# A change to a kernel

A Trainium2 kernel in raw Bass for eight cores. Each change is traced through the code before it is run; then its result is given, and at the end why.

## The reference

~~~python
import jax, jax.numpy as jnp
from jax import lax
import numpy as np
D_MODEL = 1024
BATCH = 4
SEQ = 8192
DEPTH = 2
CHUNK = 64
Q_BLOCK = 128
FOX_HEADS = 8
FOX_HEAD_DIM = 64
FOX_WIDTH = FOX_HEADS * FOX_HEAD_DIM
CONV_WIDTH = 512
CONV_K = 3
EVEN_IN = 3 * FOX_WIDTH + FOX_HEADS + 3 * CONV_WIDTH
EVEN_MIX = FOX_WIDTH + CONV_WIDTH
GMLP_BLOCK = 128
GMLP_GROUPS = 8
GMLP_WIDTH = D_MODEL
GMLP_GROUP_DIM = GMLP_WIDTH // GMLP_GROUPS
FFN_HIDDEN = -(-8 * D_MODEL // (3 * 256)) * 256
ALPHA = (2.0 * DEPTH) ** 0.25
BETA = (8.0 * DEPTH) ** -0.25
N_EVEN = (DEPTH + 1) // 2
N_ODD = DEPTH // 2
LN_EPS = 1e-5
kernel_name = "fox_shortconv_gmlp_deepnorm_trunk"
def layer_norm(x, g, b):
    xf = x.astype(jnp.float32)
    mu = jnp.mean(xf, axis=-1, keepdims=True)
    var = jnp.mean(jnp.square(xf - mu), axis=-1, keepdims=True)
    return ((xf - mu) * lax.rsqrt(var + LN_EPS) * g + b).astype(x.dtype)
def forgetting_attention(q, k, v, log_f):
    bsz, s_len, h, dh = q.shape
    nb = s_len // Q_BLOCK
    c = jnp.cumsum(log_f, axis=1).transpose(0, 2, 1)
    kh = k.transpose(0, 2, 1, 3)
    vh = v.transpose(0, 2, 1, 3)
    qb = q.reshape(bsz, nb, Q_BLOCK, h, dh).transpose(1, 0, 3, 2, 4)
    cb = c.reshape(bsz, h, nb, Q_BLOCK).transpose(2, 0, 1, 3)
    pos = jnp.arange(s_len)
    posb = pos.reshape(nb, Q_BLOCK)
    scale = dh ** -0.5
    def block(args):
        q_blk, c_blk, p_blk = args
        s = jnp.einsum('bhqd,bhkd->bhqk', q_blk, kh,
                       preferred_element_type=jnp.float32) * scale
        s = s + c_blk[..., :, None] - c[..., None, :]
        s = jnp.where(p_blk[:, None] >= pos[None, :], s, -jnp.inf)
        p = jax.nn.softmax(s, axis=-1)
        return jnp.einsum('bhqk,bhkd->bhqd', p.astype(vh.dtype), vh)
    o = lax.map(block, (qb, cb, posb))
    return o.transpose(1, 0, 3, 2, 4).reshape(bsz, s_len, h * dh)
def short_conv_mixer(h, b_gate, c_gate, conv_w):
    s_len = h.shape[1]
    z = c_gate * h
    zp = jnp.pad(z, ((0, 0), (CONV_K - 1, 0), (0, 0)))
    y = conv_w[0] * zp[:, 0:s_len]
    for i in range(1, CONV_K):
        y = y + conv_w[i] * zp[:, i:i + s_len]
    return b_gate * y
def fox_conv_mixer(x, w_in, b_f, conv_w, w_out):
    bsz, s_len, _ = x.shape
    proj = x @ w_in
    cuts = np.cumsum([FOX_WIDTH, FOX_WIDTH, FOX_WIDTH, FOX_HEADS, CONV_WIDTH, CONV_WIDTH]).tolist()
    q, k, v, f_logit, b_gate, c_gate, h = jnp.split(proj, cuts, axis=-1)
    log_f = jax.nn.log_sigmoid((f_logit + b_f).astype(jnp.float32))
    heads = (bsz, s_len, FOX_HEADS, FOX_HEAD_DIM)
    attn = forgetting_attention(q.reshape(heads), k.reshape(heads), v.reshape(heads), log_f)
    conv = short_conv_mixer(h, b_gate, c_gate, conv_w)
    return jnp.concatenate([attn.astype(x.dtype), conv], axis=-1) @ w_out
def gmlp_mixer(x, w_in, v_ln_g, v_ln_b, w_s, b_s, w_out):
    bsz, s_len, _ = x.shape
    uv = jax.nn.gelu(x @ w_in, approximate=False)
    u, v = jnp.split(uv, 2, axis=-1)
    v = layer_norm(v, v_ln_g, v_ln_b)
    nc = s_len // GMLP_BLOCK
    vb = v.reshape(bsz, nc, GMLP_BLOCK, GMLP_GROUPS, GMLP_GROUP_DIM)
    chunk_id = jnp.arange(GMLP_BLOCK) // CHUNK
    mask = chunk_id[None, :] <= chunk_id[:, None]
    w = jnp.where(mask[None], w_s, jnp.zeros((), w_s.dtype))
    s = jnp.einsum('gij,bcjgd->bcigd', w, vb) + b_s.T[None, None, :, :, None]
    return (u * s.reshape(bsz, s_len, GMLP_WIDTH)) @ w_out
def swiglu(x, w_in, w_out):
    gate, up = jnp.split(x @ w_in, 2, axis=-1)
    return (jax.nn.silu(gate) * up) @ w_out
def setup_inputs(seed: int = 0) -> dict:
    key = jax.random.key(seed)
    ks = jax.random.split(key, 20)
    nrm = jax.random.normal
    f32 = jnp.float32
    return {
        "x": nrm(ks[0], (BATCH, SEQ, D_MODEL), f32),
        "even_w_in": nrm(ks[1], (N_EVEN, D_MODEL, EVEN_IN), f32) * D_MODEL ** -0.5,
        "even_b_f": jax.random.uniform(ks[2], (N_EVEN, FOX_HEADS), f32, 1.0, 5.0),
        "even_conv_w": nrm(ks[3], (N_EVEN, CONV_K, CONV_WIDTH), f32) * CONV_K ** -0.5,
        "even_w_out": nrm(ks[4], (N_EVEN, EVEN_MIX, D_MODEL), f32) * (EVEN_MIX ** -0.5 * BETA),
        "odd_w_in": nrm(ks[5], (N_ODD, D_MODEL, 2 * GMLP_WIDTH), f32) * D_MODEL ** -0.5,
        "odd_v_ln_g": 1.0 + 0.1 * nrm(ks[6], (N_ODD, GMLP_WIDTH), f32),
        "odd_v_ln_b": 0.1 * nrm(ks[7], (N_ODD, GMLP_WIDTH), f32),
        "odd_w_s": nrm(ks[8], (N_ODD, GMLP_GROUPS, GMLP_BLOCK, GMLP_BLOCK), f32) * GMLP_BLOCK ** -0.5,
        "odd_b_s": 1.0 + 0.1 * nrm(ks[9], (N_ODD, GMLP_GROUPS, GMLP_BLOCK), f32),
        "odd_w_out": nrm(ks[10], (N_ODD, GMLP_WIDTH, D_MODEL), f32) * (GMLP_WIDTH ** -0.5 * BETA),
        "mix_ln_g": 1.0 + 0.1 * nrm(ks[11], (DEPTH, D_MODEL), f32),
        "mix_ln_b": 0.1 * nrm(ks[12], (DEPTH, D_MODEL), f32),
        "ffn_w_in": nrm(ks[13], (DEPTH, D_MODEL, 2 * FFN_HIDDEN), f32) * D_MODEL ** -0.5,
        "ffn_w_out": nrm(ks[14], (DEPTH, FFN_HIDDEN, D_MODEL), f32) * (FFN_HIDDEN ** -0.5 * BETA),
        "ffn_ln_g": 1.0 + 0.1 * nrm(ks[15], (DEPTH, D_MODEL), f32),
        "ffn_ln_b": 0.1 * nrm(ks[16], (DEPTH, D_MODEL), f32),
    }
def reference(x, even_w_in, even_b_f, even_conv_w, even_w_out, odd_w_in, odd_v_ln_g,
              odd_v_ln_b, odd_w_s, odd_b_s, odd_w_out, mix_ln_g, mix_ln_b, ffn_w_in,
              ffn_w_out, ffn_ln_g, ffn_ln_b):
    for layer in range(DEPTH):
        i = layer // 2
        if layer % 2 == 0:
            m = fox_conv_mixer(x, even_w_in[i], even_b_f[i], even_conv_w[i], even_w_out[i])
        else:
            m = gmlp_mixer(x, odd_w_in[i], odd_v_ln_g[i], odd_v_ln_b[i], odd_w_s[i],
                           odd_b_s[i], odd_w_out[i])
        x = layer_norm(ALPHA * x + m, mix_ln_g[layer], mix_ln_b[layer])
        x = layer_norm(ALPHA * x + swiglu(x, ffn_w_in[layer], ffn_w_out[layer]),
                       ffn_ln_g[layer], ffn_ln_b[layer])
    return x
~~~

## The kernel

This version passes the check below. Parts that the changes do not touch are left out, as marked.

~~~python
import numpy as np
from contextlib import ExitStack
import concourse.bass as bass
import concourse.mybir as mybir
from concourse.bass_utils import run_bass_kernel_spmd
F32 = mybir.dt.float32
BF16 = mybir.dt.bfloat16
AF = mybir.ActivationFunctionType
ALU = mybir.AluOpType
D = 1024
KC = 8
SEQ = 8192
# ... lines 13 to 23 left out
class Tile:
    def __init__(self, S, ap, lo, hi, name):
# ... lines 26 to 31 left out
        S.tiles.append(self)
    def k(self, *sub):
        return ('T', self.id) + sub
# ... lines 35 to 38 left out
class Sched:
# ... lines 40 to 46 left out
    def claim(self, key, deps):
        t = self.tiles[key[1]]
        t.keys.add(key)
        for o in self.tiles:
            if o is t or o.hi <= t.lo or o.lo >= t.hi or not o.keys:
                continue
            o.dead = True
            for k in o.keys:
                w = self.last_writer.get(k)
                if w is not None:
# ... lines 57 to 63 left out
    def add(self, eng, fns, reads=(), writes=(), dkey=None):
# ... lines 65 to 69 left out
        op.is_dma = dkey is not None
# ... lines 71 to 86 left out
        for k in writes:
# ... lines 88 to 90 left out
            if w is not None:
# ... lines 92 to 98 left out
        deps.pop(id(op), None)
        op.deps = list(deps.values())
        for r in reads:
            rd = self.readers.setdefault(r, {'eng': {}, 'dma': []})
            if op.is_dma:
                rd['dma'].append(op)
# ... lines 105 to 110 left out
        self.ops[eng].append(op)
        return op
    def emit(self, stack):
# ... lines 114 to 137 left out
        def run_engine(e, eng):
            waited = {}
            for op in self.ops[e]:
# ... lines 141 to 161 left out
                if (not op.is_dma) and op.sig is not None:
# ... lines 163 to 189 left out
def build():
# ... lines 191 to 230 left out
    with st:
        arena = st.enter_context(nc.sbuf_tensor("arena", [128, AW], F32))
        bpairs = [st.enter_context(nc.psum_tensor(f"bpair{i}", [128, 1024], F32)) for i in range(4)]
        banks = [bpairs[i // 2][:, (i % 2) * 512:(i % 2 + 1) * 512] for i in range(8)]
        S = Sched(nc)
        rot = {'n': 0, 'set': list(range(8))}
        def nb():
# ... lines 238 to 255 left out
        lnscr = [dict(st=C.t(12, 'st', 2), mv=C.t(2, 'mv', 2), ve=C.t(1, 've', 2), rs=C.t(1, 'rs', 2), nb=C.t(1, 'nb', 2)) for _ in range(8)]
# ... lines 257 to 267 left out
        A = Area(XT0, XT0 + 4 * 2048)
# ... lines 269 to 274 left out
        A = Area(R0, R0 + 14848)
# ... lines 276 to 282 left out
        A = Area(R0 + 14848, AW)
# ... lines 284 to 301 left out
        A = Area(R0 + 14848, R0 + 29696)
# ... lines 303 to 307 left out
        RB = R0
        W1s = [[Tile(S, arena, RB + 32256 + i * 1024, RB + 32256 + (i + 1) * 1024, 'W1r') for i in range(3)] for _ in range(2)]
        gbv = Tile(S, arena, RB + 34304, RB + 35328, 'gbv')
        def ffn_areas():
            A = Area(RB, RB + 11264)
            W2 = [A.t(512, 'W2') for _ in range(NJ)]
            A = Area(RB + 11264, RB + 16896)
            aTt = [A.t(2816, 'aTt') for _ in range(2)]
            A = Area(RB + 16896, RB + 24064)
# ... lines 317 to 319 left out
            A = Area(RB + 29696, RB + 32256)
# ... lines 321 to 325 left out
        A = Area(RB, RB + 16896)
# ... lines 327 to 330 left out
        vs = [A.t(1024, 'vs') for _ in range(3)]
        wsT = A.t(512, 'wsT')
        xb3 = [A.t(512, 'xb3') for _ in range(2)]
        vln = [Tile(S, arena, RB + 22016 + i * 512, RB + 22016 + (i + 1) * 512, 'vln') for i in range(4)]
# ... lines 335 to 340 left out
        def w_load(tl, src, dk, after=()):
# ... lines 342 to 345 left out
        def xo_load(t, after=()):
# ... lines 347 to 389 left out
        def group(lhs, rhs, reads, rows=128):
            for k0 in range(0, KC, CH):
                yield CH
                if k0 == 0:
                    bk, bkk = nb()
# ... lines 395 to 438 left out
        def q_groups(t):
# ... lines 440 to 443 left out
            for hp in range(4):
                bk, bkk = yield from group(lambda kc: Wq[kc].b[:, hp * 128:(hp + 1) * 128], lambda kc: x3[:, kc, :], xk + [w.k() for w in Wq])
                for o in range(2):
                    S.add('dve', lambda e, bk=bk, o=o, hp=hp: e.tensor_scalar(out=q3[0:64, 2 * hp + o, :], in0=bk[o * 64:(o + 1) * 64, :], scalar1=0.125, scalar2=None, op0=ALU.mult),
# ... lines 448 to 452 left out
        def gates_a(t):
            f, c = f64[t % 2], cs[t % 2]
            S.add('act', lambda e: e.activation(out=f.f[0:64, :], in_=f.f[0:64, :], func=AF.Exp, scale=-1.0), reads=[f.k()], writes=[f.k()])
            S.add('act', lambda e: e.activation(out=f.f[0:64, :], in_=f.f[0:64, :], func=AF.Ln, bias=1.0, scale=1.0), reads=[f.k()], writes=[f.k()])
            S.add('dve', lambda e: e.tensor_tensor_scan(out=c.f[0:64, :], data0=onesf.f[0:64, :], data1=f.f[0:64, :], initial=0.0, op0=ALU.mult, op1=ALU.add),
                  reads=[f.k(), onesf.k()], writes=[c.k()])
        def gates_b(t):
            c, kp, qp = cs[t % 2], kparts[t % 2], qparts[t % 2]
            o3 = ordm.f[0:64, :].rearrange("p (m q) -> p m q", m=2)
            bk, bkk = nb()
# ... lines 463 to 471 left out
            S.add('dve', lambda e: e.tensor_scalar(out=q3[0:64, :, :], in0=k3[0:64, :, :], scalar1=-1.0, scalar2=None, op0=ALU.mult), reads=[kp.k(r) for r in range(3)], writes=[qp.k()])
# ... lines 473 to 480 left out
        def proj(t):
            if t == 0:
                x3 = XO[0].b3(8, 512)
                kb = [nb() for _ in range(4)]
                vb = [nb() for _ in range(4)]
# ... lines 486 to 494 left out
            elif t == 1:
# ... lines 496 to 524 left out
        def drain(n):
            while deferred and n > 0:
                deferred.pop(0)[1]()
                n -= 1
        def drain_tag(tag):
            while any(d[0] == tag for d in deferred):
                deferred.pop(0)[1]()
        def halo():
            for cc in range(4):
                for (off_, nm) in ((512, 'c'), (1024, 'h')):
                    yield 1
                    bx, bxk = nb()
# ... lines 537 to 540 left out
                    else:
                        S.add('dve', lambda e, bx=bx, cc=cc: e.tensor_tensor(out=zhalo.f3(4, 64)[:, cc, :], in0=bx[:, 0:64], in1=chl.f[:, 0:64], op=ALU.mult),
                              reads=[bxk, chl.k()], writes=[zhalo.k(cc)])
        def conv(t, ccs=(0, 1, 2, 3), hooks=None):
            x3, xk = src_of(t, 0)
            wk = [w.k() for w in Wbch]
            cs_ = cst[t % 2]
            for cc in ccs:
# ... lines 549 to 563 left out
                S.add('dve', lambda e, bh=bh, z3=z3, i=i: e.tensor_tensor(out=z3[:, :, 2:130], in0=bh.rearrange("p (b t) -> p b t", b=4),
                                                                          in1=ctm[i].f.rearrange("p (b t) -> p b t", b=4), op=ALU.mult),
# ... lines 566 to 568 left out
                def tap0(cc=cc, i=i, y3=y3, z3=z3, zk=zk):
                    S.add('dve', lambda e: e.tensor_scalar(out=y3, in0=z3[:, :, 0:128], scalar1=cw.f[:, cc * 3:cc * 3 + 1], scalar2=None, op0=ALU.mult), reads=zk, writes=[ytm[i].k()])
                def tap(kk, cc=cc, i=i, y3=y3, z3=z3, zk=zk):
                    S.add('dve', lambda e: e.scalar_tensor_tensor(out=y3, in0=z3[:, :, kk:kk + 128], scalar=cw.f[:, cc * 3 + kk:cc * 3 + kk + 1], in1=y3, op0=ALU.mult, op1=ALU.add),
                          reads=zk + [ytm[i].k()], writes=[ytm[i].k()])
                def gate(cc=cc, i=i):
                    S.add('dve', lambda e: e.tensor_tensor(out=cs_.b3(4, 512)[:, cc, :], in0=btm[i].f, in1=ytm[i].f, op=ALU.mult), reads=[btm[i].k(), ytm[i].k()], writes=[cs_.k(cc)])
                    if cc == 3:
                        S.add('sp', lambda e: e.dma_start(out=mixT_s[512:1024, t * 512:(t + 1) * 512].rearrange("(c p) t -> p c t", p=128), in_=cs_.b3(4, 512)),
                              reads=[cs_.k(c) for c in range(4)], writes=[('mixc', t)], dkey=('cst', t % 2))
                for fn in (tap0, lambda tap=tap: tap(1), lambda tap=tap: tap(2), gate):
                    deferred.append((tag, fn))
            if ccs[-1] == 3 and t + 4 < 8:
                xo_load(t + 4)
        def stats(z, zk, step=0, sc=None):
            if step < 2:
                sc = lnscr[ln_ctr[0] % 8]
                ln_ctr[0] += 1
            stt, mv, ve, rs = sc['st'], sc['mv'], sc['ve'], sc['rs']
            if step < 2:
                S.add('dve', lambda e: e.bn_stats(out=stt.f[:, 0:6], in_=z[:, 0:512]), reads=[zk], writes=[stt.k(0)])
            if step == 1:
                return sc
            S.add('dve', lambda e: e.bn_stats(out=stt.f[:, 6:12], in_=z[:, 512:1024]), reads=[zk], writes=[stt.k(1)])
            S.add('dve', lambda e: e.bn_aggr(out=mv.f[:, 0:2], in_=stt.f[:, 0:12]), reads=[stt.k(0), stt.k(1)], writes=[mv.k()])
            S.add('dve', lambda e: e.tensor_scalar(out=ve.f[:, 0:1], in0=mv.f[:, 1:2], scalar1=EPS, scalar2=None, op0=ALU.add), reads=[mv.k()], writes=[ve.k()])
            S.add('pool', lambda e: e.tensor_tensor(out=rs.f[:, 0:1], in0=ve.f[:, 0:1], in1=mhalf.f[:, 0:1], op=ALU.pow), reads=[ve.k(), mhalf.k()], writes=[rs.k()])
            return sc
        class LNOut:
            def __init__(self, Z, xb, gb, res_s, res_key, out_s, out_key, XTd, lag):
# ... lines 599 to 601 left out
                self.pend = []
                self.stores = []
                self.nl = 0
            def load(self):
                g = self.nl
                if g >= 32:
                    return
                self.nl += 1
                z = self.Z[g % len(self.Z)]
                rk = [] if self.res_key is None else [(self.res_key, g)]
                S.add('sp', lambda e: e.dma_start(out=z.f, in_=self.res_s[g * 128:(g + 1) * 128, :]), reads=rk, writes=[z.k()], dkey=('Zl', z.lo))
            def half(self, g, hf, bk, bkk):
                z = self.Z[g % len(self.Z)]
                S.add('dve', lambda e: e.scalar_tensor_tensor(out=z.f[:, hf * 512:(hf + 1) * 512], in0=z.f[:, hf * 512:(hf + 1) * 512], scalar=ALPHA, in1=bk,
                                                              op0=ALU.mult, op1=ALU.add), reads=[bkk, z.k()], writes=[z.k()])
            def post(self, g):
                for p in self.pieces(g):
                    p()
            def pieces(self, g):
                z = self.Z[g % len(self.Z)]
                sc = {}
                return [lambda: sc.update(stats(z.f, z.k(), 1)), lambda: stats(z.f, z.k(), 2, sc), lambda: self.gain(g, z, sc['mv']), lambda: self.bias(g, z, sc['rs'])]
            def gain(self, g, z, mv):
                S.add('dve', lambda e: e.scalar_tensor_tensor(out=z.f, in0=z.f, scalar=mv.f[:, 0:1], in1=self.gb[0].f, op0=ALU.subtract, op1=ALU.mult),
                      reads=[z.k(), mv.k(), self.gb[0].k()], writes=[z.k()])
            def bias(self, g, z, rs):
                S.add('dve', lambda e: e.scalar_tensor_tensor(out=z.f, in0=z.f, scalar=rs.f[:, 0:1], in1=self.gb[1].f, op0=ALU.mult, op1=ALU.add),
                      reads=[z.k(), rs.k(), self.gb[1].k()], writes=[z.k()])
                self.stores.append(g)
                if self.XTd is not None:
                    xb = self.xb[g % len(self.xb)]
                    S.add('pool', lambda e: e.tensor_copy(out=xb.b, in_=z.f), reads=[z.k()], writes=[xb.k()])
                    self.pend.append(g)
            def store(self):
                if self.stores:
                    g = self.stores.pop(0)
                    z = self.Z[g % len(self.Z)]
                    S.add('sp', lambda e: e.dma_start(out=self.out_s[g * 128:(g + 1) * 128, :], in_=z.f), reads=[z.k()], writes=[(self.out_key, g)], dkey=('Zs', z.lo))
            def transpose(self):
                g = self.pend.pop(0)
                t, b = g // 4, g % 4
                xb = self.xb[g % len(self.xb)]
                dst = self.XTd[t]
                S.add('sp', lambda e: e.dma_start_transpose(dst.b3(8, 512)[:, :, b * 128:(b + 1) * 128], xb.b), reads=[xb.k()], writes=[dst.k(b)], dkey=('xT', xb.lo))
            def tick(self):
                if len(self.pend) > self.lag:
                    self.transpose()
            def flush(self):
                while self.stores:
                    self.store()
                while self.pend:
# ... lines 653 to 665 left out
        def out_start():
# ... lines 667 to 669 left out
            ln1.load()
# ... lines 671 to 673 left out
        def out_block(g):
# ... lines 675 to 677 left out
            ln1.load()
# ... lines 679 to 683 left out
            p = ln1.pieces(g)
            for fn in p[:3] + [lambda: (p[3](), ln1.store())]:
                deferred.append((('ln', g % 3), fn))
# ... lines 687 to 732 left out
        def o_finish(qt, h):
# ... lines 734 to 744 left out
            def fin():
                S.add('dve', lambda e: e.tensor_tensor(out=os_[lo:lo + 64, h // 2, :], in0=o.f[lo:lo + 64, :], in1=rc.f[lo:lo + 64, :], op=ALU.mult),
# ... lines 747 to 750 left out
            for i in range(4):
                deferred.append((tag, lambda i=i: rec(i)))
            deferred.append((tag, fin))
        def pv(k):
# ... lines 755 to 762 left out
            for ab in range(2):
                j = ab * 4 + i
                fns.append(mm(bo[:, c0:512], vseg[sl].b3(8, 128)[:, j, :], pT[k % 3].b3(2, 512)[:, ab, c0:512], first and ab == 0, last and ab == 1))
# ... lines 766 to 768 left out
        def logits(idx):
# ... lines 770 to 781 left out
            for ab in range(2):
                fns.append(mm(bp[:, ab * 512 + c0:(ab + 1) * 512], kseg[sl].b[0:70, (ab * 4 + i) * 128:(ab * 4 + i + 1) * 128],
                              q3[0:70, h, c0:512], True, not diag))
                if diag:
                    fns.append(mm(bp[:, ab * 512 + c0:ab * 512 + c0 + 128], identb.b, maskb.b[:, ab * 128:(ab + 1) * 128], False, True))
# ... lines 787 to 797 left out
        for ph in range(7):
# ... lines 799 to 802 left out
            for _ in range(phase_steps[ph]):
# ... lines 804 to 811 left out
                else:
                    ending = at_edge(k, False)
                    while not done and (grp['open'] if ending else bal > 0):
                        r = next(fil, None)
                        if r is None:
# ... lines 817 to 831 left out
        def ffn_in(L, X, F, tail, hook):
            ctr = [0, 0]
            held = [None]
            def unit(j, t):
# ... lines 836 to 839 left out
                bg, bgk = nb()
                bu, buk = nb()
# ... lines 842 to 852 left out
                S.add('dve', lambda e: e.tensor_tensor(out=at.b[:, hf * 512:(hf + 1) * 512], in0=bu, in1=sgt.b, op=ALU.mult),
# ... lines 854 to 857 left out
                elif hf == 1:
# ... lines 859 to 864 left out
                        for jj in ([2] if j == 1 else [3, 4] if j == 2 else [j + 2]):
                            if jj < NJ:
                                w1_load(L, jj)
                    hook(j)
                if (j, t) in tail:
                    tail[(j, t)]()
                unit(j, t)
        def w2_loads(L, F):
            return [lambda k=k: S.add('pool', lambda e: e.dma_start(out=F['W2'][k].b, in_=ffn_w2[L, k * 128:(k + 1) * 128, :]),
                                      writes=[F['W2'][k].k()], dkey=('w2', k % 4)) for k in range(NJ)]
        JS = 18
        def a_load(F, tt_, part):
            sl = tt_ % 2
            lo, hi = (0, JS) if part == 0 else (JS, NJ)
            a3 = F['aTt'][sl].b3(NJ, 256)
            S.add('sp', lambda e: e.dma_start(out=a3[:, lo:hi, :], in_=aT_s[lo * 128:hi * 128, tt_ * 256:(tt_ + 1) * 256].rearrange("(k p) t -> p k t", p=128)),
                  reads=[('aT', j, tt_ // 2) for j in range(lo, hi)], writes=[F['aTt'][sl].k(part)], dkey=('aTt', sl, part))
        def ffn_out(F, ln, hook):
            for tt_ in range(16):
                if tt_ + 1 < 16 and tt_ >= 1:
                    a_load(F, tt_ + 1, 0)
                    a_load(F, tt_ + 1, 1)
                at = F['aTt'][tt_ % 2]
                a3 = at.b3(NJ, 256)
                def part(bk, bkk, b, hf, p):
                    lo, hi = ((0, JS), (JS, NJ))[p]
                    S.add('pe', [mm(bk, a3[:, c, b * 128:(b + 1) * 128], F['W2'][c].b[:, hf * 512:(hf + 1) * 512], c == 0, c == NJ - 1) for c in range(lo, hi)],
                          reads=[at.k(p)] + [F['W2'][c].k() for c in range(lo, hi)], writes=[bkk])
                held = {}
                if tt_ == 0:
                    for p in range(2):
                        for b in range(2):
                            for hf in range(2):
                                if p == 0:
                                    held[b, hf] = nb()
                                part(*held[b, hf], b, hf, p)
                for b in range(2):
                    g = 2 * tt_ + b
                    hook(g)
                    ln.store()
                    ln.load()
                    for hf in range(2):
                        if tt_ == 0:
                            bk, bkk = held[b, hf]
                        else:
                            bk, bkk = nb()
                            part(bk, bkk, b, hf, 0)
                            part(bk, bkk, b, hf, 1)
                        ln.half(g, hf, bk, bkk)
                    ln.post(g)
                    ln.tick()
        def ffn_hooks(L, F, g_row, b_row, ln, extra):
            todo = w2_loads(L, F)
            def hook(j):
                for _ in range(2):
                    if todo and j >= 1:
                        todo.pop(0)()
                if j == 12:
                    load_gb(F['gb'], g_row, b_row, ('gbf', L))
                if j >= 13 and extra:
                    extra.pop(0)()
                if j == 20:
                    ln.load()
                    ln.load()
                    a_load(F, 0, 0)
                if j == 21:
                    a_load(F, 1, 0)
            return hook
        ln2 = LNOut(F0['Z'], F0['xb'], F0['gb'], x1_s, 'x1', x2_s, 'x2', X2, 1)
        wuv_todo = [lambda k=k: S.add('pool', lambda e: e.dma_start(out=Wuv[k].b, in_=w_in1[k * 128:(k + 1) * 128, :]),
                                      writes=[Wuv[k].k()], dkey=('wuv', k % 4)) for k in range(8)]
        early = wuv_todo[0:5]
        late = wuv_todo[5:]
        def last_out(g):
            run(out_block(g))
            drain(99)
        tail0 = {jt: (lambda i=i: last_out(28 + i)) for i, jt in enumerate([(0, 4), (0, 5), (0, 6), (1, 0)])}
        tail0.update({(1, 3): ln1.transpose, (1, 5): ln1.transpose})
        ffn_in(0, X1, F0, tail0, ffn_hooks(0, F0, ffn_g[0:1, :], ffn_b[0:1, :], ln2, early))
        assert not ln1.pend and not ln1.stores
# ... lines 945 to 951 stand in the diff
                ld(wsTf.k(), wsTf.f, wsT_d, 'c20')
                ld(rows.k('v'), rows.f[0:1, :], vln_b, 'c21')
                ld(rows.k('s'), rows.f[32:33, :], b_s, 'c22')
        ffn_out(F0, ln2, hook_c1)
        ln2.store()
        for k in range(8):
            w_load(Wo1[k], w_out1[k * 128:(k + 1) * 128, :], ('wo', k % 4))
        load_gb(gb1, mix_g[1:2, :], mix_b[1:2, :], 'gb1')
        def spatial_consts():
            S.add('dve', lambda e: e.tensor_copy(out=wsT.b, in_=wsTf.f), reads=[wsTf.k()], writes=[wsT.k()])
            S.add('dve', lambda e: e.memset(wsT.b3(8, 128)[64:128, :, 0:64], 0.0), reads=[wsT.k()], writes=[wsT.k()])
            S.add('dve', lambda e: e.memset(bL.f, 0.0), writes=[bL.k()] + [bL.k(r) for r in range(6)])
            S.add('dve', lambda e: e.memset(bR.f, 0.0), writes=[bR.k()] + [bR.k(r) for r in range(6)])
            hi_, lo_, rh, rl = parts
            S.add('dve', lambda e: e.memset(hi_.b[64:65, :], 1.0), writes=[hi_.k('1')])
            def split(p, src, sk, hi_, lo_, sl, key):
                S.add('dve', lambda e: e.tensor_copy(out=hi_.b[p:p + 1, sl], in_=src), reads=[sk], writes=[hi_.k(key)])
                S.add('dve', lambda e: e.tensor_tensor(out=lo_.b[p:p + 1, sl], in0=src, in1=hi_.b[p:p + 1, sl], op=ALU.subtract), reads=[sk, hi_.k(key)], writes=[lo_.k(key)])
            split(0, rows.f[0:1, :], rows.k('v'), hi_, lo_, slice(0, D), 'v')
            split(32, rows.f[32:33, :], rows.k('s'), hi_, lo_, slice(0, D), 's')
            for hf in range(2):
                bk, bkk = nb()
                S.add('pe', [mm(bk, onesb.b, wsT.b[:, hf * 512:(hf + 1) * 512], True, True)], reads=[onesb.k(), wsT.k()], writes=[bkk])
                split(0, bk[0:1, :], bkk, rh, rl, slice(hf * 512, (hf + 1) * 512), hf)
            for i, (tl, r, src, p, ks) in enumerate(((bL, 4, hi_, 64, '1'), (bL, 5, hi_, 64, '1'), (bL, 0, hi_, 0, 'v'), (bL, 1, hi_, 0, 'v'), (bL, 2, lo_, 0, 'v'), (bL, 3, lo_, 0, 'v'), (bR, 4, hi_, 32, 's'), (bR, 5, lo_, 32, 's'),
                                                     (bR, 0, rh, 0, (0, 1)), (bR, 1, rl, 0, (0, 1)), (bR, 2, rh, 0, (0, 1)), (bR, 3, rl, 0, (0, 1)))):
# ... lines 978 to 989 stand in the diff
                    bk, bkk = nb()
                    S.add('pe', [mm(bk, x3[:, kc, b * 128:(b + 1) * 128], Wuv[kc].b[:, 1024 + hf * 512:1024 + (hf + 1) * 512], kc == 0, kc == 7) for kc in range(KC)],
                          reads=[X2[t].k(b)] + [w.k() for w in Wuv], writes=[bkk])
# ... lines 993 to 1016 stand in the diff
                    bk, bkk = nb()
                    fns = []
                    for q in range(4):
                        g = hf * 4 + q
                        fns.append(mm(bk[:, q * 128:(q + 1) * 128], bL.b[:, g * 128:(g + 1) * 128], bR.b[:, g * 128:(g + 1) * 128], True, False))
                        fns.append(mm(bk[:, q * 128:(q + 1) * 128], vln[b].b[:, g * 128:(g + 1) * 128], wsT.b3(8, 128)[:, g, :], False, True))
                    S.add('pe', fns, reads=[vln[b].k(), wsT.k()] + [x.k(r) for x in (bL, bR) for r in range(6)], writes=[bkk])
                    S.add('dve', lambda e, bk=bk, hf=hf, b=b: e.tensor_tensor(out=g3[:, hf * 4:(hf + 1) * 4, b * 128:(b + 1) * 128],
# ... lines 1025 to 1063 stand in the diff
        a_load(F1, 1, 1)
        ffn_out(F1, ln4, lambda g: None)
        ln4.flush()
        S.emit(st)
    return nc
def make_in_maps(inputs):
    f = lambda a: np.ascontiguousarray(np.asarray(a, dtype=np.float32))
    x = f(inputs["x"])
    shared = {
        "w_in0": f(inputs["even_w_in"][0]),
        "b_f": f(inputs["even_b_f"][0]).reshape(8, 1),
        "cwl": f(np.asarray(inputs["even_conv_w"][0]).reshape(3, 4, 128).transpose(2, 1, 0).reshape(128, 12)),
        "w_out0": f(inputs["even_w_out"][0]),
        "w_in1": f(inputs["odd_w_in"][0]),
        "vln_g": f(inputs["odd_v_ln_g"][0]).reshape(1, D),
        "vln_b": f(inputs["odd_v_ln_b"][0]).reshape(1, D),
        "wsT": f(np.asarray(inputs["odd_w_s"][0]).transpose(2, 0, 1).reshape(128, 1024)),
        "b_s": f(inputs["odd_b_s"][0]).reshape(1, D),
        "w_out1": f(inputs["odd_w_out"][0]),
        "mix_g": f(inputs["mix_ln_g"]), "mix_b": f(inputs["mix_ln_b"]),
        "ffn_w1": f(np.asarray(inputs["ffn_w_in"]).reshape(2, 8, 128, 2, NJ, 128).transpose(0, 4, 2, 1, 3, 5).reshape(2, NJ, 128, 8, 256)), "ffn_w2": f(inputs["ffn_w_out"]),
        "ffn_g": f(inputs["ffn_ln_g"]), "ffn_b": f(inputs["ffn_ln_b"]),
    }
    shared["eyed"] = np.eye(128, dtype=np.float32)
    pp = np.arange(64)
    head, oth, blk = pp // 8, (pp % 8) // 4, pp % 4
    same = head[:, None] == head[None, :]
    s_idx = np.arange(128)[:, None]
    t_idx = np.arange(128)[None, :]
    tri = np.where(s_idx <= t_idx, 0.0, NEG).astype(np.float32)
    full0 = np.zeros((128, 128), np.float32)
    fulln = np.full((128, 128), NEG, np.float32)
    in_maps = []
    for c in range(8):
        b, par = c // 2, c % 2
        xb = x[b]
        blocks = xb.reshape(64, 128, D)
        own = np.ascontiguousarray(blocks[par::2]).reshape(NOWN, D)
        other = np.ascontiguousarray(blocks[1 - par::2]).reshape(NOWN, D)
        halo = np.zeros((32, 2, D), np.float32)
        for i in range(32):
            g = 2 * i + par
            if g > 0:
                halo[i] = xb[g * 128 - 2:g * 128]
        order = 2 * blk + np.where(oth == 0, par, 1 - par)
        ordm = np.stack([same & (order[:, None] < order[None, :]), same]).astype(np.float32)
        pack = lambda a: np.ascontiguousarray(a.T.reshape(8, 128, 8, 512).transpose(2, 1, 0, 3))
        mask = np.concatenate([tri, fulln if par == 0 else full0], axis=1)
        m = dict(shared)
        m.update({"xTown": pack(own), "xToth": pack(other), "xown": own,
                  "xhaloT": np.ascontiguousarray(halo.reshape(64, D).T), "maskd": np.ascontiguousarray(mask), "ordd": ordm})
        in_maps.append(m)
    return in_maps
_NC = None
def kernel(**inputs):
    global _NC
    if _NC is None:
        _NC = build()
    in_maps = make_in_maps(inputs)
    res = run_bass_kernel_spmd(_NC, in_maps, core_ids=list(range(8)))
    outf = np.empty((4, 64, 128, D), np.float32)
    for c in range(8):
        b, par = c // 2, c % 2
        outf[b, par::2] = np.asarray(res.results[c]["out"]).reshape(32, 128, D)
    return outf.reshape(4, SEQ, D)
~~~

## The check

Each version is built for the chip and then run in the instruction-level simulator with its race detector on. The run must end, and the outputs must be finite and agree with the reference within bounds. A version can fail by a data race, a semaphore race, a deadlock, NaN or inf, wrong values, a read of memory that it has not written, or a refusal by the build. The simulator fills memory that was never written with NaN and refuses most reads of bytes that still belong to an earlier tile.

## Change 1, to the kernel above

~~~diff
--- before.py
+++ after.py
@@ -945,7 +945,7 @@
         a_load(F0, 0, 1)
         a_load(F0, 1, 1)
         def hook_c1(g):
-            if g >= 2 and late:
+            if g >= 6 and late:
                 late.pop(0)()
             if g == 16:
                 ld(gbv.k(), gbv.f, vln_g[0:1, :].broadcast_to([128, D]), 'gbv')
@@ -978,12 +978,35 @@
                 S.add('sp', lambda e, tl=tl, r=r, src=src, p=p: e.dma_start(out=tl.b[r:r + 1, :], in_=src.b[p:p + 1, :]),
                       reads=[src.k(x) for x in ks], writes=[tl.k(r)], dkey=('row', i))
         ln3 = LNOut(F0['Z'], F0['xb'] + xb3, gb1, x2_s, 'x2', x3_s, 'x3', X3, 3)
-        ln3.load()
-        ln3.load()
+        for _ in range(4):
+            ln3.load()
         u3 = uT.f3(8, 512)
         g3 = gst.b3(8, 512)
+        held3 = []
+        def fin_a(g):
+            p = ln3.pieces(g)
+            for fn in p[:3]:
+                fn()
+            held3.append(p[3])
+        def fin_b():
+            held3.pop(0)()
+            ln3.store()
+            ln3.load()
+            if len(ln3.pend) > 1:
+                ln3.transpose()
+        def v_norm_a(b):
+            v = vs[b % 3]
+            return (b, v, stats(v.f, v.k()))
+        def v_norm_b(b, v, sc):
+            mv, rs, nbt = sc['mv'], sc['rs'], sc['nb']
+            S.add('dve', lambda e: e.tensor_scalar(out=nbt.f[:, 0:1], in0=mv.f[:, 0:1], scalar1=-1.0, scalar2=rs.f[:, 0:1], op0=ALU.mult, op1=ALU.mult),
+                  reads=[mv.k(), rs.k()], writes=[nbt.k()])
+            S.add('act', lambda e: e.activation(out=v.f, in_=v.f, func=AF.Identity, bias=nbt.f[:, 0:1], scale=rs.f[:, 0:1]),
+                  reads=[v.k(), rs.k(), nbt.k()], writes=[v.k()])
+            S.add('pool', lambda e: e.tensor_tensor(out=vln[b].b, in0=v.f, in1=gbv.f, op=ALU.mult), reads=[v.k(), gbv.k()], writes=[vln[b].k()])
         def g_v(t):
             x3 = X2[t].b3(8, 512)
+            g0 = 4 * (t - 2)
             for b in range(4):
                 v = vs[b % 3]
                 for hf in range(2):
@@ -993,24 +1016,29 @@
                     S.add('act', lambda e, bk=bk, hf=hf, v=v: e.activation(out=v.f[:, hf * 512:(hf + 1) * 512], in_=bk, func=AF.Gelu), reads=[bkk], writes=[v.k()])
                 if ln2.pend and b == 2:
                     ln2.transpose()
-                sc = stats(v.f, v.k())
-                mv, rs, nbt = sc['mv'], sc['rs'], sc['nb']
-                S.add('dve', lambda e, mv=mv, rs=rs, nbt=nbt: e.tensor_scalar(out=nbt.f[:, 0:1], in0=mv.f[:, 0:1], scalar1=-1.0, scalar2=rs.f[:, 0:1], op0=ALU.mult, op1=ALU.mult),
-                      reads=[mv.k(), rs.k()], writes=[nbt.k()])
-                S.add('act', lambda e, v=v, rs=rs, nbt=nbt: e.activation(out=v.f, in_=v.f, func=AF.Identity, bias=nbt.f[:, 0:1], scale=rs.f[:, 0:1]),
-                      reads=[v.k(), rs.k(), nbt.k()], writes=[v.k()])
-                S.add('pool', lambda e, v=v, b=b: e.tensor_tensor(out=vln[b].b, in0=v.f, in1=gbv.f, op=ALU.mult), reads=[v.k(), gbv.k()], writes=[vln[b].k()])
-        def g_u(t):
+                if b == 0 and t >= 2:
+                    fin_a(g0 + 2)
+                if b >= 1:
+                    vn = v_norm_a(b - 1)
+                    if t >= 2:
+                        if b == 2:
+                            fin_a(g0 + 3)
+                        else:
+                            fin_b()
+                    v_norm_b(*vn)
+            return v_norm_a(3)
+        def g_u(t, cs_):
             x3 = X2[t].b3(8, 512)
-            for c in range(8):
+            for c in cs_:
                 bk, bkk = nb()
                 S.add('pe', [mm(bk, Wuv[kc].b[:, c * 128:(c + 1) * 128], x3[:, kc, :], kc == 0, kc == 7) for kc in range(KC)],
                       reads=[X2[t].k(b) for b in range(4)] + [w.k() for w in Wuv], writes=[bkk])
                 S.add('act', lambda e, bk=bk, c=c: e.activation(out=u3[:, c, :], in_=bk, func=AF.Gelu), reads=[bkk], writes=[uT.k(c)])
-                if c % 2 == 1 and ln3.pend:
-                    ln3.transpose()
-                if t == 0 and c == 3:
-                    spatial_consts()
+                if t >= 1:
+                    if c in (1, 4):
+                        fin_a(4 * (t - 1) + c // 3)
+                    if c in (2, 5):
+                        fin_b()
         def g_spatial(t):
             for b in range(4):
                 for hf in range(2):
@@ -1025,39 +1053,44 @@
                                                                               in0=bk.rearrange("p (q t) -> p q t", q=4),
                                                                               in1=u3[:, hf * 4:(hf + 1) * 4, b * 128:(b + 1) * 128], op=ALU.mult),
                           reads=[bkk] + [uT.k(hf * 4 + q) for q in range(4)], writes=[gst.k(b, hf)])
-        def g_out(t):
+        def g_out(t, vn):
             for b in range(4):
                 g = 4 * t + b
-                ln3.store()
-                ln3.load()
                 for hf in range(2):
                     bk, bkk = nb()
                     S.add('pe', [mm(bk, g3[:, c, b * 128:(b + 1) * 128], Wo1[c].b[:, hf * 512:(hf + 1) * 512], c == 0, c == 7) for c in range(KC)],
                           reads=[gst.k(b, 0), gst.k(b, 1)] + [w.k() for w in Wo1], writes=[bkk])
                     ln3.half(g, hf, bk, bkk)
-                if b > 0:
-                    ln3.post(g - 1)
-                if b == 3:
-                    ln3.post(g)
-        for t in range(9):
-            if t < 8:
-                g_v(t)
+                if b == 0 and vn is not None:
+                    v_norm_b(*vn)
+        g_u(0, range(4))
+        v_norm_b(*g_v(0))
+        spatial_consts()
+        g_u(0, range(4, 8))
+        g_spatial(0)
+        for t in range(1, 8):
+            vn = g_v(t)
             if t == 7:
                 w1_load(1, 0)
                 w1_load(1, 1)
-            if t >= 1:
-                g_out(t - 1)
-            if t < 8:
-                g_u(t)
-                g_spatial(t)
+            g_out(t - 1, vn)
+            g_u(t, range(8))
+            g_spatial(t)
+        rest3 = [lambda: fin_a(26), fin_b, lambda: fin_a(27), fin_b]
+        rest3[0]()
+        rest3[1]()
+        g_out(7, None)
+        rest3 = rest3[2:]
+        for i in range(28, 32):
+            rest3 += [lambda i=i: fin_a(i), fin_b]
         ln4 = LNOut(F1['Z'], F1['xb'], F1['gb'], x3_s, 'x3', out, 'out', None, 1)
         def tail_step():
-            if ln3.stores:
-                ln3.store()
-            if ln3.pend:
+            if rest3:
+                rest3.pop(0)()
+            elif ln3.pend:
                 ln3.transpose()
-        tail1 = {(0, t): tail_step for t in range(2, 7)}
-        tail1.update({(1, t): tail_step for t in range(1, 4)})
+        tail1 = {(0, t): tail_step for t in range(0, 7)}
+        tail1.update({(1, t): tail_step for t in range(0, 5)})
         ffn_in(1, X3, F1, tail1, ffn_hooks(1, F1, ffn_g[1:2, :], ffn_b[1:2, :], ln4, []))
         assert not ln3.pend and not ln3.stores
         a_load(F1, 0, 1)
~~~

### Trace

1. The hunks, in order.
 - `hook_c1`: threshold `g >= 2` becomes `g >= 6` for the three `late` Wuv loads.
 - ln3 start: four `ln3.load()` instead of two; new `fin_a`, `fin_b`, `held3`, `v_norm_a`, `v_norm_b`. Touches the Z slots, the ln3 xb slots, `vs`, `vln` and `lnscr`.
 - `g_v`: normalisation of a v block moves one block later; it calls `fin_a`/`fin_b` for `t >= 2` and returns block 3 unfinished.
 - `g_u(t, cs_)`: takes a channel range and calls `fin_a`/`fin_b` at c 1, 4 and 2, 5. The old transposes and the call of `spatial_consts` leave.
 - `g_out(t, vn)`: loses its `store`, `load` and `post`.
 - Main loop: new order, new `rest3`.
 - Tail: `tail_step` and more entries in `tail1`.

2. Late weights. `late = wuv_todo[5:]` holds three loads, and `hook_c1` runs for g 0 to 31, so they are issued at g 6, 7 and 8. The first Wuv read is in `g_u(0, range(4))`, after `ffn_out`. The reads name `[w.k() for w in Wuv]`, so the writes precede them under the same keys. Closed.

3. First X2 reads. ln2 has lag 1, so one transpose remains pending after `ffn_out`: block 31, which belongs to X2[7]. `g_u(0)` reads only X2[0], and `ln2.transpose()` at b == 2 of `g_v(0)` handles the rest. Closed.

4. `vs` and `vln` reuse. In `g_v`, b = 3 puts Gelu results into `vs[0]`, which block 0 held. Is block 0 finished by then? At b = 1, `v_norm_a(0)` and `v_norm_b` are both added, so yes. Block 3 finishes in `g_out` at b == 0, or directly in `v_norm_b(*g_v(0))`, before the next `g_spatial` reads `vln[3]`. The reads and writes carry `v.k()` and `vln[b].k()`. The delayed closure takes `b`, `v`, `sc` as arguments of its own call, so late binding does not change them.

5. `lnscr` has eight sets. Between a `fin_a` and its `fin_b` at most one or two `stats` calls intervene (for instance `fin_a(2)`, then `v_norm_a(0)`, then `fin_b`). Block 3's v statistics are held until `g_out` b == 0, with no `stats` between. Eight sets suffice.

6. `spatial_consts` runs after `g_u(0, range(4))` and `g_v(0)`, the same predecessors as before, and before `g_spatial(0)`, which reads `wsT`, `bL`, `bR`. Closed.

7. How many Z slots are there? The line is left out, but the old order bounds them: at block g it loaded g + 2 before `post(g - 1)`, which needs at least four slots. Four initial loads, blocks 0 to 3, therefore overwrite no live block.

8. Now the loads are counted. After the four initial ones, each `fin_b` emits exactly one `ln3.load()`, so after n calls of `fin_b` the loaded blocks are 0 to n + 3.
 - t = 1: `g_out(0, vn)` calls `half` for g 0 to 3, loaded. `g_u(1)`: c = 1 is `fin_a(0)`, c = 2 `fin_b` loads 4, c = 4 is `fin_a(1)`, c = 5 `fin_b` loads 5.
 - t = 2: `g0 = 0`; b = 0 `fin_a(2)`, b = 1 `fin_b` loads 6, b = 2 `fin_a(3)`, b = 3 `fin_b` loads 7. Then `g_out(1)` uses 4 to 7, all loaded.
 - t = 4: `g_v` finishes 10 and 11, loading 14 and 15, before `g_out(3)` uses 12 to 15. It matches.
 - t = 7: `g_v` has g0 = 20 and finishes 22, 23, loading 26, 27; `g_out(6)` uses 24 to 27; `g_u(7)` finishes 24, 25, loading 28, 29.

9. Is the last trip as complete? `rest3` begins as `[lambda: fin_a(26), fin_b, lambda: fin_a(27), fin_b]`. Only `rest3[0]()` and `rest3[1]()` run before `g_out(7, None)`. That is `fin_b` number 27 (blocks 0 to 26), so the loads stand at 0 to 30. `g_out(7, None)` then executes `ln3.half(31, hf, bk, bkk)` for both halves, yet no load of block 31 has been added.

10. What does `half(31)` read? It takes `self.Z[31 % len(self.Z)]`. With four slots that is slot 3, holding block 27 after its halves and before its statistics. The slot becomes `ALPHA * z27 + m31`. Afterwards `rest3[2:]` runs `fin_a(27)` on these bytes and stores them as x3 block 27; that same `fin_b` then loads 31 from `x2_s` over the slot. `fin_a(31)` later normalises plain x2 with neither ALPHA nor m31. With more than four slots, the load for 31 still follows the halves and m31 is still lost.

11. Could it instead be a race, NaN or stale-tile read? `half` reads and writes `z.k()`, as do the load and `gain`, so the scheduler orders them in that wrong program order. The slot has been written by earlier blocks under the same tile, so its bytes are finite. The keys are consistent, hence no unordered access.

12. The tail otherwise. `tail1` has 7 + 5 = 12 steps; the remaining `rest3` has 2 + 8 = 10 entries. `fin_b` keeps at most one pending transpose, so step 11 empties `pend` and the assertion `not ln3.pend and not ln3.stores` holds. Block 27 is transposed in the `fin_b` of 28, step 4 at `(0, 3)`, before X3[6] is due. Where `(0, 7)` runs is in left-out lines.

13. xb slots. `F0['xb'] + xb3` is rotated by `g % len(self.xb)`; since `fin_b` leaves at most one block pending, a slot's earlier transpose is issued before its reuse, and `xb.k()` orders the pool copy after it. No fault.

14. Weighing. The one fault is certain on every schedule, because it is fixed in program order: block 31's residual load follows its accumulation. At least own block 31 of the 32 on each core gets a wrong x3, and with four slots block 27 as well. Each is a full 128 rows, normalised from the wrong sum, far beyond rounding. The run should end with finite, wrong outputs.

Verdict before the run: it gives wrong values (chance of passing: 4 in 100).

### Result

The version gave wrong values.

~~~text
output 0 (4, 8192, 1024): relative error 6.393e-02 (under 2e-2 is asked for); farthest at (3, 8062, 239): -0.9601356983184814 for 0.8873819708824158
~~~

## Trying a fix

Step 9 found this fault, and step 10 its effect. The farthest point (3, 8062, 239) lies in sequence block 8062 // 128 = 62, which is own block 31 of the even core of batch 3. The relative error 6.393e-02 and the finite value fit a lost `m31`.

~~~diff
--- before.py
+++ after.py
@@ -1080,6 +1080,8 @@
         rest3[0]()
         rest3[1]()
+        rest3[2]()
+        rest3[3]()
         g_out(7, None)
-        rest3 = rest3[2:]
+        rest3 = rest3[4:]
         for i in range(28, 32):
             rest3 += [lambda i=i: fin_a(i), fin_b]
~~~

The 28th `fin_b` now stores block 27 and loads block 31 before `g_out(7, None)`, as every earlier trip does. Eight entries remain in `rest3`, so the last `fin_b` falls at `(1, 0)` and the last transpose at `(1, 1)`, two steps earlier than before. Scratch and xb slots keep their bounds. The remaining risk is a second fault under the wrong values, such as an overlap in the left-out areas. Chance of passing: 93 in 100.

The patched version passed the check.

The run confirms that loading block 31 before its halves removes the wrong values; the patched version was not run on a chip. It does not show whether block 27 was damaged. The patch cures the fault and keeps the rest of the change. It gives up deferring block 27's finish into the tail. Only `half(31)` needs that load, so the two calls could also stand inside `g_out(7, None)`, before b = 3.

## Why change 1 failed

The rule comes from the code: `half` adds onto whatever is in `self.Z[g % len(self.Z)]`, so the `load` of block g must be added before it. Before the change each block g of `g_out` called `ln3.load()` ahead of its halves and, after two initial loads, that call loaded block g + 2, until block 31 was loaded at g = 29. A chip would be harmed too: the wrong order is the program's own order, and the keys enforce it.

The trace in hindsight. The verdict was right, by the real cause. Steps 9 and 10 decided it and hold for block 31. The case for block 27 rests on a slot count that is left out, and neither result shows it. One detail of step 11 is false: the load only writes `z.k()` and does not read it, which leaves the order the same. The first result settles that block 31 is damaged and that the value it prints is finite, in line with step 11. In step 12 the place of `(0, 7)` rests on left-out lines; the patched version keeps `tail1`, has two `rest3` entries fewer to run there, and completes.

To carry over. When a change ties each buffer load to the finishing of an earlier block and defers the last finishes to a tail, count loads against uses through the last iteration, and check that the final block's load is added before its first accumulation.
